# A change to a kernel

A Trainium2 kernel in raw Bass. Each change is traced through the code before it is run; then its result is given, and at the end why.

## The inputs

From the reference program:

~~~python
D_MODEL = 2048
BATCH = 1
SEQ = 256
DEPTH = 1
DEC_BATCH = 8
DEC_SEQ = 4
PAST_LEN = 1024
PAGE_SIZE = 128
HEAD_DIM = 64
D_MIX = D_MODEL
D_ATT = D_MIX // 4
D_SSD = D_MIX // 2
D_LRU = D_MIX - D_ATT - D_SSD
H_ATT = D_ATT // HEAD_DIM
H_SSD = D_SSD // HEAD_DIM
SSD_GROUPS = 2
SSD_STATE = 128
SSD_CHUNK = 128
CONV_W = 4
SSD_CONV_DIM = D_SSD + 2 * SSD_GROUPS * SSD_STATE
LRU_BLOCKS = D_LRU // HEAD_DIM
LRU_BW = D_LRU // LRU_BLOCKS
LRU_C = 8.0
D_FF = ((8 * D_MODEL // 3 + 127) // 128) * 128
Q_BLOCK = 128
RMS_EPS = 1e-6
IN_SIZES = (D_ATT, D_ATT, D_ATT, H_ATT, D_SSD, SSD_CONV_DIM, H_SSD, D_LRU, D_LRU)
N_IN = sum(IN_SIZES)
kernel_name = "hymba_fox_ssd_rglru_macaron_step"
F32 = jnp.float32
~~~

The reference program's inputs, by name, type and shape:

~~~text
x_prompt: float32 [1, 256, 2048]
x_sample: float32 [8, 4, 2048]
cache_k: float32 [1, 80, 128, 8, 64]
cache_v: float32 [1, 80, 128, 8, 64]
cache_logf: float32 [1, 80, 128, 8]
page_table: int32 [8, 8]
state_ssd: float32 [1, 8, 16, 64, 128]
state_ssd_conv: float32 [1, 8, 3, 1536]
state_lru: float32 [1, 8, 512]
state_lru_conv: float32 [1, 8, 3, 512]
ffn1_norm: float32 [1, 2048]
ffn1_w_gate: float32 [1, 2048, 5504]
ffn1_w_up: float32 [1, 2048, 5504]
ffn1_w_down: float32 [1, 5504, 2048]
mix_norm: float32 [1, 2048]
w_in: float32 [1, 2048, 5144]
fox_b_f: float32 [1, 8]
ssd_conv_w: float32 [1, 4, 1536]
ssd_conv_b: float32 [1, 1536]
ssd_dt_bias: float32 [1, 16]
ssd_a_log: float32 [1, 16]
ssd_d: float32 [1, 16]
ssd_norm: float32 [1, 1024]
lru_conv_w: float32 [1, 4, 512]
lru_conv_b: float32 [1, 512]
lru_w_a: float32 [1, 8, 64, 64]
lru_b_a: float32 [1, 512]
lru_w_x: float32 [1, 8, 64, 64]
lru_b_x: float32 [1, 512]
lru_lambda: float32 [1, 512]
w_out: float32 [1, 2048, 2048]
ffn2_norm: float32 [1, 2048]
ffn2_w_gate: float32 [1, 2048, 5504]
ffn2_w_up: float32 [1, 2048, 5504]
ffn2_w_down: float32 [1, 5504, 2048]
final_norm: float32 [2048]
~~~

## The kernel

This version passes the check below. Parts that the changes do not touch are left out, as marked.

~~~python
from contextlib import ExitStack
import numpy as np
import concourse.bass as bass
from concourse import mybir
F32 = mybir.dt.float32
F32R = mybir.dt.float32r
I32 = mybir.dt.int32
ACT = mybir.ActivationFunctionType
ALU = mybir.AluOpType
AX = mybir.AxisListType
P = 128
D = 2048
KT = D // P
NP_, ND, NT = 256, 8, 4
NS = ND * NT
N = NP_ + NS
DFF = 5504
FT = DFF // P
GROUPS = (15, 15, 13)
HG = max(GROUPS)
EPS = 1e-6
H_ATT, H_SSD, HD, ST = 8, 16, 64, 128
PAGE, PAGES = 128, 8
PAST = PAGE * PAGES
POOLP = 80
VRING = 4
SEGW = 3 * P + NS
CW = 4
HC = CW - 1
XBC, DSSD, DLRU = 1536, 1024, 512
XT_, LT_ = XBC // P, DLRU // P
LRU_C = 8.0
O_Q, O_K, O_V, O_F, O_Z = 0, 512, 1024, 1536, 1544
O_XBC, O_DT, O_G, O_U = 2568, 4104, 4120, 4632
BIG = 1.0e30
MIX = 1
IN_TILES, OUT_TILES = 41, 32
LOADS = 4
R_CW, R_CB, R_LW, R_LB, R_BA, R_BX, R_LAM, R_NRM = 0, 48, 60, 76, 80, 84, 88, 92
NPAR = 100
AT = {}
class Plan:
    def __init__(self, nc, at, end):
        self.nc, self.at, self.end = nc, at, end
    def __call__(self, name, shape, dtype=F32):
        size = 4 * int(np.prod(shape[1:]))
        t = self.nc.alloc_sbuf_tensor_at(name, list(shape), dtype, offset=self.at)
        AT[name] = self.at
        self.at += -(-size // 32) * 32
        assert self.at <= self.end, (name, self.at, self.end)
        return t
def build(nc, I, O):
    ctx = ExitStack()
    sems = {}
    def sem(name):
        if name not in sems:
            sems[name] = ctx.enter_context(nc.semaphore(name))
        return sems[name]
# ... lines 59 to 77 left out
    XAT = fixed.at
    xT = fixed("xT", [P, KT, N])
    ARENA = fixed.at
    ffn = Plan(nc, ARENA, SB1)
    h_hi = ffn("h_hi", [P, HG, N], F32R)
    h_lo = ffn("h_lo", [P, HG, N], F32R)
    sg = ffn("sg", [P, 2, N])
    hm = ffn("hm", [P, 2, N])
    fin = Plan(nc, ARENA, SB1)
    mix = Plan(nc, XAT, SB1)
    kpage = mix("kpage", [P, 4, 512])
    qblk = mix("qblk", [P, 4, 4, 32])
    vpage = mix("vpage", [P, VRING, 512])
    kts = mix("kts", [P, 2, 512])
    bias = mix("bias", [P, PAST])
    assert mix.at == AT["vpage"] + 2 * VRING * 2048
    vpages = Plan(nc, AT["vpage"], mix.at)("vpages", [P, 2 * VRING, 512])
    ps = mix("ps", [P, PAST + NS])
    att_o = ps[:, 0:512]
# ... lines 97 to 101 left out
    masks = mix("masks", [P, 2, NS])
    A1 = mix.at
    pid = mix("pid", [1, ND * PAGES], I32)
    lfo = mix("lfo", [P, 3, H_ATT])
# ... lines 106 to 109 left out
    sc48 = mix("sc48", [P, 3, N])
    nat = mix("nat", [P, 3, 144])
    nat_e = mix("nat_e", [P, 48])
    negc = mix("negc", [P, N])
# ... lines 114 to 133 left out
    LATE = mix.at
    xsT = mix("xsT", [P, 12, N])
    attT = mix("attT", [P, 4, N])
    uT = mix("uT", [P, 4, N])
    gT = mix("gT", [P, 4, N])
    pro = Plan(nc, LATE, SB1)
    xnat = pro("xnat", [P, 3, D])
    gnat = pro("gnat", [64, P])
    pnat = pro("pnat", [NPAR, P])
    early = Plan(nc, LATE, SB1)
    lfp = early("lfp", [64, PAGE, H_ATT])
    sfx = early("sfx", [64, H_ATT, PAGE + 1])
    later = early("later", [64, 64])
    hin = Plan(nc, AT["attT"], AT["gnat"])
    histn = hin("histn", [HC * ND, 16 * P])
    h0n = hin("h0n", [ND, DLRU])
    ep = Plan(nc, XAT, A1)
    lru_r = ep("lru_r", [P, 4, N])
    lru_i = ep("lru_i", [P, 4, N])
    assert ep.at <= AT["vpage"]
    ep = Plan(nc, ARENA, A1)
    xsn = ep("xsn", [P, 3, DSSD])
    bnat = ep("bnat", [P, 3, 256])
    cbm = ep("cbm", [P, 2, SEGW])
    zT = ep("zT", [P, 8, N])
    lst = ep("lst", [P, 4, 9])
    lseg = ep("lseg", [P, 2, SEGW])
    mseg = ep("mseg", [P, 2, SEGW])
    sst = ep("sst", [P, 2, 512])
    hout = Plan(nc, AT["vpage"], ARENA)("hout", [P, 2, 512])
    bexp = Plan(nc, AT["xn_hi"] + 4 * 4 * N, AT["xn_lo"])("bexp", [2 * NS, 2, ND, P])
    snew = Plan(nc, AT["sst"], A1)("snew", [P, 2, 512])
    def over(other, name, shape):
        return Plan(nc, AT[other], SB1)(name, shape)
    h0 = Plan(nc, AT["xn_lo"] + 4 * 4 * N, AT["ident"])("h0", [P, 4, 512])
    grs = over("lwa", "grs", [P, 3, 2, N])
    m_hi = Plan(nc, AT["lseg"], A1)("m_hi", [P, 8, N], F32R)
    m_lo = Plan(nc, AT["attT"], AT["gT"])("m_lo", [P, 8, N], F32R)
    h0t = over("gT", "h0t", [P, 2, 512])
    ys = over("uT", "ys", [P, 1024])
    lrs = over("lwa", "lrs", [P, 512])
    gsq = over("xsn", "gsq", [P, 2, NS])
    fin.at += 4 * KT * N
    yT = Plan(nc, AT["xn_hi"], AT["xn_lo"])("yT", [P, KT, N])
    ynat = fin("ynat", [P, 3, D])
    bank = [ctx.enter_context(nc.psum_tensor(f"bank{i}", [P, 512], F32)) for i in range(8)]
    STAT = 7
    seg, at = {}, 0
    for f in range(2):
        for g, n in enumerate(GROUPS):
            for what, m in (("up", 2 * n), ("down", KT)):
                seg[what, f, g] = at
                at += m
        if f == 0 and MIX:
            seg["in"], seg["out"] = at, at + IN_TILES
            at += IN_TILES + OUT_TILES
    FF0 = {(f, g): f * FT + sum(GROUPS[:g]) for f in range(2) for g in range(3)}
    XA0 = {(f, g): (f * 3 + g) * KT + f * MIX * OUT_TILES for f in range(2) for g in range(3)}
    XO0 = 3 * KT
    NORM = {"ffn1": (0, 0, 0), "mix": (1, XO0, 1), "ffn2": (1 + MIX, XA0[1, 0], 2), "final": (2 + MIX, XA0[1, 2] + KT, 3)}
    FN = [NORM["ffn1"][0], NORM["ffn2"][0]]
    def cols(w, k0, nk, c0, width=P):
        rows = w.rearrange("(k p) c -> p k c", p=P)
        return rows[:, k0:k0 + nk, bass.ds(c0, width)]
    def tile_ap(buf, slot, nk):
        return buf[:, slot, 0:nk * P]
    WG = [I["ffn1_w_gate"][0], I["ffn2_w_gate"][0]]
    WU = [I["ffn1_w_up"][0], I["ffn2_w_up"][0]]
    WD = [I["ffn1_w_down"][0], I["ffn2_w_down"][0]]
    IN0, OUT0 = seg["in"], seg["out"]
    T_Q, T_K, T_V, T_X, T_U, T_G, T_Z = 1, 5, 9, 13, 25, 29, 33
    IN_COL = [O_F] + [o + P * j for o, c in ((O_Q, 4), (O_K, 4), (O_V, 4), (O_XBC, 12), (O_U, 4), (O_G, 4), (O_Z, 8))
                      for j in range(c)]
    x_save = nc.dram_tensor("x_save", [P, KT, N], F32, kind="Internal").ap()
    suf_d = nc.dram_tensor("suf_d", [ND, H_ATT, PAST], F32, kind="Internal").ap()
    SC, CS, WDC = 0, 1, 2
    SR = slice(32, 48)
    SX = slice(NS, 2 * NS)
    def sampled(ap):
        return ap.rearrange("p (b t) -> p b t", t=NT)
    def strided(ap, at, *dims):
        return bass.AP(ap.tensor, ap.offset + at, [list(ap.ap[0])] + [list(d) for d in dims])
    def windows(ap, at):
        return strided(ap, at, (HC + NT, ND), (1, NT))
    STEPS = [("in", 0), ("in", 1), ("in", 2), ("gates", 0), ("in", 3), ("gates", 1), ("in", 4), ("gates", 2), ("in", 5)]
    STEPS += [("turn_gates",), ("in", 6), ("lam",), ("in", 7), ("suffix",)]
    STEPS += [("in", t) for t in range(8, T_X + 1)] + [("turn_kv",)]
    tiles = iter(range(T_X + 1, IN_TILES))
    def tile():
        return [("in", next(tiles))]
    for n in range(H_ATT + 2):
        STEPS += [("prompt", n)] + [("keys", n)] * (n < PAGES) + [("keys_end", 0)] * (n == PAGES) + [("max", 0)] * (n > PAGES) + tile()
    STEPS += [("probs", 0)]
    for n in range(PAGES):
        STEPS += [("values", n)] + [("scale", 0)] * (n == PAGES - 1) + [("keys", PAGES + n)] + tile()
    STEPS += [("merge_heads", 0), ("keys_end", 1)] + tile() + [("max", 1)] + tile() + [("probs", 1)]
    for what, pages in (("lru_gates", (8, 9)), ("lru_decay", (10,)), ("lru_scan", (11, 12)), ("lru_out", (13,))):
        STEPS += [(what,)] + [("values", n) for n in pages] + tile()
    STEPS += [("values", 14), ("values", 15), ("scale", 1)] + tile() + [("merge_heads", 1)]
    heads = iter(range(H_SSD + 2))
    def ssd(n):
        return [("ssd", next(heads)) for _ in range(n)]
    STEPS += [("turn_x", b) for b in range(3)] + [("scores",), ("hist", 0), ("hist", 1)] + tile()
    STEPS += [("hist", 2), ("hist", 3)] + ssd(2) + tile()
    STEPS += ssd(2) + [("in", IN_TILES), ("merge", 0)]
    outs = iter(range(KT))
    for n, h in enumerate(heads):
        STEPS += [("ssd", h)] + ([("out", next(outs))] if n % 2 == 0 else [])
    STEPS += [("decay_x",), ("out", next(outs)), ("state", 0), ("state", 1)]
    for u in range(2 * ND + 1):
        STEPS += [("unit", u)] + ([("out", next(outs))] if u in (2, 6, 10) else [])
        STEPS += [("gate_prompt", u // 2) if u % 2 == 0 else ("sum_prompt", u // 2)] * (u < 2 * ND)
    rest = [("out", n) for n in outs]
    STEPS += [("carry",)] + rest[0:1]
    for n in range(4):
        STEPS += [("groups", n)] + rest[1 + n:2 + n if n < 3 else None]
    JOB = {}
    for step in STEPS:
        what, i = step[0], step[-1]
        names = {"suffix": [("later",)], "turn_gates": [("nat",), ("dec",)],
                 "turn_kv": [(x, b) for b in range(3) for x in "kv"],
                 "keys": [("kt", u) for u in range(4 * i, 4 * i + 4)] if what == "keys" else [],
                 "probs": [("pt", i, q) for q in range(3)], "merge_heads": [("heads", i)],
                 "lru_gates": [(x, c) for c in range(4) for x in ("r", "i")],
                 "hist": [("hist", i)], "lru_out": [("lru_state",)],
                 "turn_x": [("x", i, 0), ("x", i, 1), ("b", i)], "scores": [("cb", 0), ("cb", 1)],
                 "state": [("state", i)], "carry": [("ys",)], "groups": [("mean",)] if i == 0 else []}.get(what, [])
        if what == "prompt":
            names = [("sc", i)] * (i < H_ATT) + [("p", i - 1)] * (1 <= i <= H_ATT) \
                + [("pv", i - 2)] * (i >= 2)
        if what == "ssd":
            names = [("acs", i)] * (i < H_SSD) + [("y", (i - 3) // 2)] * (i >= 3 and i % 2)
        if what == "unit":
            names = ([("ht", i)] if i < 2 * ND else []) + ([("up", i - 1)] if i else [])
        for name in names:
            JOB[name] = len(JOB)
    def page_of(u):
        return (u // 32 * 4 + u % 4) * PAGES + u % 32 // 4
    def key_slot(r):
        return kts[:, r, :] if r < 2 else kvn[:, r - 2, 0:512]
    def value_slot(u):
        w = u - 32
        if w < 0:
            return u % VRING, u // VRING + 1
        slot = w % (2 * VRING)
        return slot, w // (2 * VRING) + 1 + (32 // VRING if slot < VRING else 0)
    def in_bank(t):
        return bank[t % 2 if t else 4]
    def side(*name):
        return bank[5 + JOB[name] % 3]
    def claim(pe, *name):
        j = JOB[name]
        if j >= 3:
            pe.wait_ge(sem(f"side_read{j % 3}"), j // 3)
        return side(*name)
    def side_done(*name):
        return sem(f"side_done{JOB[name] % 3}")
    def side_read(*name):
        return sem(f"side_read{JOB[name] % 3}")
    def take(eng, *name):
        eng.wait_ge(side_done(*name), JOB[name] // 3 + 1)
        return side(*name)
    def copied(eng, *name):
        eng.wait_ge(side_read(*name), JOB[name] // 3 + 1)
    def h0_of(name, u):
        t = I[name] if name in I else O[name]
        return t[0, 4 * (u % 2):4 * (u % 2) + 4, u // 2 * 2:u // 2 * 2 + 2].rearrange("b e p n -> (e p) b n")
    def copies(ap, n):
        return ap.unsqueeze(1).to_broadcast([ap.shape[0], n, ap.shape[1]])
    def copied_rows(b):
        return P if b < 2 else 2 * NS
    def seg_slot(h):
        return mseg[:, h % 3, :] if h % 3 < 2 else mseg3[:]
    def spread(ap, n):
        return ap.unsqueeze(2).to_broadcast([ap.shape[0], ap.shape[1], n])
    def back(ap):
        step, n = ap.ap[-1]
        return bass.AP(ap.tensor, ap.offset + step * (n - 1), [list(d) for d in ap.ap[:-1]] + [[-step, n]])
    def rows_of(blk):
        return P if blk < 2 else NS
    def toks(blk):
        return slice(blk * P, blk * P + rows_of(blk))
    PAIRS = ((slice(0, NP_), 0, slice(0, NP_)), (slice(NP_, 3 * P), 1, slice(P, NP_)),
             (slice(3 * P, SEGW), 2, slice(NP_, N)))
    block = ctx.enter_context(nc.Block())
    @block.sync
    def _(sp):
# ... lines 321 to 323 left out
        def load(base, it4, j, src, nk):
            i = base + j + it4
            if not isinstance(i, int) or i >= LOADS:
                sp.wait_ge(sem("lo_done"), i - LOADS + 1)
            elif i == 1:
                sp.wait_ge(sem("x_loaded1"), 16)
            elif i:
                sp.wait_ge(sem(f"raw_ready{i - 1}"), 16)
            slot = (base + j) % LOADS
            sp.dma_start(tile_ap(wraw, slot, nk).rearrange("p (k c) -> p k c", k=nk), src)\
                .then_inc(sem(f"raw_ready{slot}"), 16)
        for f in range(2):
# ... lines 336 to 351 left out
            if f == 0 and MIX:
# ... lines 353 to 360 left out
                def load_out(part, it4, j):
                    slot = (OUT0 + j) % LOADS
                    sp.wait_ge(sem("lo_done"), it4 + (OUT0 + part * KT + j - LOADS + 1))
                    for a, q in enumerate(((0, 3), (1, 2))[part]):
                        sp.dma_start(wraw[:, slot, a * 512:(a + 1) * 512].rearrange("p (k c) -> p k c", k=4),
                                     wo[:, q, :, bass.ds(it4 * P + j * P, P)])\
                            .then_inc(sem(f"wo_half{slot}" if a else f"raw_ready{slot}"), 16)
                def load_mix(n):
                    if n < IN_TILES:
                        load(IN0, 0, n, cols(win, 0, KT, IN_COL[n], P), KT)
                    else:
                        n -= IN_TILES
                        load_out(n // KT, 0, n % KT)
                def load_page(buf, slot, name, u):
                    at = page_of(u)
                    page = sp.value_load(pid[0:1, at:at + 1], min_val=0, max_val=POOLP - 1)
                    sp.dma_start(buf[:, slot, :],
                                 I[name][0].rearrange("n s h d -> (n s) (h d)")[bass.ds(page * PAGE, PAGE), :])\
                        .then_inc(sem(f"{name}_loaded{slot}"), 16)
                def value_page_free(u):
                    w = u - 32
                    if 4 <= w < 8:
                        sp.wait_ge(sem("scores_read"), 2)
                    elif w >= 8:
                        sp.wait_ge(sem("vpage_used"), u - 2 * VRING + 1)
                    elif u >= VRING:
                        sp.wait_ge(sem("vpage_used"), u - VRING + 1)
                def load_h0(u):
                    sp.dma_start(h0[:, u % 4, :].rearrange("q (j n) -> q j n", j=4), h0_of("state_ssd", u))\
                        .then_inc(sem(f"h0_loaded{u % 4}"), 16)
                AHEAD = LOADS - 1
# ... lines 392 to 446 left out
        for q in range(2):
            sp.wait_ge(sem(f"hist_stored{q}"), 64)
            sp.wait_ge(sem(f"snew_stored{q}"), 16 * ND)
        sp.wait_ge(sem("lru_stored"), 16 * 2)
        sp.wait_ge(sem("state_stored"), 16 * 2)
    @block.gpsimd
    def _(pool):
# ... lines 454 to 502 left out
        def sum_square(n, k):
            pool.wait_ge(sem("squared"), n * KT + k + 1)
            if isinstance(k, int) and k == 0:
                if n:
                    pool.wait_ge(sem("stat_ready"), n)
                pool.tensor_copy(ssum[:], sq[:, 0, :]).then_inc(sem("summed"), 1)
            else:
                raise AssertionError
        def sum_rest(n, k, odd):
            pool.wait_ge(sem("squared"), n * KT + k + 1)
            pool.wait_ge(sem("summed"), n * KT + k)
            pool.tensor_tensor(ssum[:], ssum[:], sq[:, odd, :], ALU.add).then_inc(sem("summed"), 1)
        def sums(n):
            sum_square(n, 0)
            sum_rest(n, 1, 1)
            with pool.Fori(1, KT // 2) as it:
                sum_rest(n, it * 2, 0)
                sum_rest(n, it * 2 + 1, 1)
# ... lines 521 to 555 left out
        KO, VO = [O["k_prompt"][0, 0], O["k_sample"][0]], [O["v_prompt"][0, 0], O["v_sample"][0]]
        for step in STEPS:
# ... lines 558 to 588 left out
            elif what == "lru_out":
                copied(pool, "lru_state")
                pool.dma_start(O["lru_state_prompt"][0], lrs[0:1, :]).then_inc(sem("lru_stored"), 16)
                pool.dma_start(O["lru_state_sample"][0], lrs[1:1 + ND, :]).then_inc(sem("lru_stored"), 16)
            elif what == "state":
                copied(pool, "state", i)
                pool.dma_start(O["ssd_state_prompt"][0, 0, 8 * i:8 * i + 8].rearrange("(j e) p n -> (e p) j n", e=2),
                               sst[:, i, :].rearrange("q (j n) -> q j n", j=4)).then_inc(sem("state_stored"), 16)
            elif what == "ssd" and 1 <= i <= H_SSD:
                h = i - 1
# ... lines 599 to 609 left out
    def _(pe):
# ... lines 611 to 643 left out
        def stat(n):
            pe.wait_ge(sem("summed"), (n + 1) * KT)
            pe.matmul(bank[STAT][:, 0:N], ones[:], ssum[:], start=True, stop=True).then_inc(sem("stat_ready"), 1)
        def products(out, slot, k, nk, rhs_hi, rhs_lo):
            hi = whi[:, slot, k * P:(k + 1) * P]
            lo = wlo[:, slot, k * P:(k + 1) * P]
            pe.matmul(out, hi, rhs_hi, start=k == 0, stop=False)
            pe.matmul(out, lo, rhs_hi, start=False, stop=False)
            return pe.matmul(out, hi, rhs_lo, start=False, stop=k == nk - 1)
        def up_pair(f, base, it4, m, first_norm):
            for j in range(2):
                i = base + it4 + 2 * m + j
                pe.wait_ge(sem("lo_done"), i + 1)
                for k in range(KT):
                    if first_norm and j == 0:
                        pe.wait_ge(sem("xn_ready"), FN[f] * KT + k + 1)
                    last = products(bank[(base + 2 * m + j) % 4][:, 0:N], (base + j) % 2, k, KT,
                                    xn_hi[:, k, :], xn_lo[:, k, :])
                last.then_inc(sem("w_used"), 1)
                if first_norm and j == 1 - f:
                    stat(FN[f])
        def mix_tensor():
            def one_row(rows, r, n=P):
                return ident[rows, r:r + 1].to_broadcast([rows.stop - rows.start, n])
            def turn(out, src, n=P):
                return pe.transpose(out, src, ident[0:n, 0:n])
            def turn_copies(out, src, many, n=P):
                if many == 1:
                    return turn(out, src, n)
                for r in range(many):
                    m = pe.matmul(out[r * NS:(r + 1) * NS, :], src, ident[0:n, 0:n], start=True, stop=True)
                return m
            def in_tile(t):
                i = IN0 + t
                pe.wait_ge(sem("lo_done"), i + 1)
                if t >= 3:
                    pe.wait_ge(sem("in_taken"), t - 1)
                for k in range(KT):
                    if t == 0:
                        pe.wait_ge(sem("xn_ready"), KT + k + 1)
                    last = products(in_bank(t)[:, 0:N], i % 2, k, KT, xn_hi[:, k, :], xn_lo[:, k, :])
                last.then_inc(sem("w_used"), 1)
                if t == 0:
                    stat(1)
            def prompt_pv(h):
                to = claim(pe, "pv", h)[(h % 2) * HD:(h % 2 + 1) * HD, :]
                at = (h % 2) * 384
                v = slice(512 + h * HD, 512 + (h + 1) * HD)
                copied(pe, "p", h)
                pe.matmul(to[:, 0:P], kvn[:, 0, v], pts[:, at:at + P], start=True, stop=True)
                pe.matmul(to[:, P:NP_], kvn[:, 0, v], pts[:, at + P:at + NP_], start=True, stop=False)
                m = pe.matmul(to[:, P:NP_], kvn[:, 1, v], pts[:, at + NP_:at + 384], start=False, stop=True)
                m.then_inc(side_done("pv", h), 1)
# ... lines 697 to 739 left out
            for step in STEPS:
# ... lines 741 to 749 left out
                elif what == "turn_gates":
                    to = claim(pe, "nat")
                    pe.wait_ge(sem("decay_ready"), 1)
                    for b in range(3):
                        for pl in range(3):
                            src = sc48[0:48, pl, toks(b)]
                            turn_copies(to[:, b * 144 + pl * 48:b * 144 + pl * 48 + 48], src, 1 if b < 2 else 2, 48)
                    turn_copies(to[:, 432:480], e48[0:48, :], 4, 48).then_inc(side_done("nat"), 1)
                    to = claim(pe, "dec")
                    for j in range(8):
# ... lines 760 to 898 left out
                elif what == "state":
                    to = claim(pe, "state", i)
                    pe.wait_ge(sem("xw_ready"), 1)
                    for j in range(4):
                        c = 4 * i + j
                        for b in range(2):
                            m = pe.matmul(to[:, j * P:(j + 1) * P], xsn[:, b, c * P:(c + 1) * P], bnat[:, b, i * ST:(i + 1) * ST],
                                          start=b == 0, stop=b == 1)
                    m.then_inc(side_done("state", i), 1)
                elif what == "unit":
                    if i < 2 * ND:
# ... lines 910 to 914 left out
                    if i:
# ... lines 916 to 922 left out
                        for q in range(4):
                            m = pe.matmul(bank[2 + c // 4][NS * q:NS * (q + 1), c % 4 * P:(c % 4 + 1) * P],
                                          cpad[:, c // 4, b0 + q, :], h0t[:, u % 2, q * P:(q + 1) * P],
                                          start=b0 == 0, stop=b0 > 0)
                        m.then_inc(sem("h0t_used"), 1)
                elif what == "carry":
                    to = claim(pe, "ys")
# ... lines 930 to 1004 left out
    def _(act):
# ... lines 1006 to 1010 left out
        rows = ((R_CW, I["ssd_conv_w"][0].rearrange("w (c p) -> (w c) p", p=P)),
                (R_CB, I["ssd_conv_b"][0].rearrange("(c p) -> c p", p=P)),
                (R_LW, I["lru_conv_w"][0].rearrange("w (c p) -> (w c) p", p=P)),
                (R_LB, I["lru_conv_b"][0].rearrange("(c p) -> c p", p=P)),
                (R_BA, I["lru_b_a"][0].rearrange("(c p) -> c p", p=P)),
                (R_BX, I["lru_b_x"][0].rearrange("(c p) -> c p", p=P)),
                (R_LAM, I["lru_lambda"][0].rearrange("(c p) -> c p", p=P)),
                (R_NRM, I["ssd_norm"][0].rearrange("(c p) -> c p", p=P)))
        for r, src in rows:
            act.dma_start(pnat[r:r + src.shape[0], :], src).then_inc(sem("params_loaded"), 16)
        def square(n, k, odd, wait_pool):
            if wait_pool:
                act.wait_ge(sem("summed"), n * KT + k - 1)
            act.activation(sq[:, odd, :], xT[:, bass.ds(k, 1), :].rearrange("p o t -> p (o t)"), ACT.Square)\
                .then_inc(sem("squared"), 1)
        def hi(base, it4, j, nk):
            i = base + it4 + j
            slot = (base + j) % LOADS
            act.wait_ge(sem(f"raw_ready{slot}"), 16 * ((base + j) // LOADS + 1) + it4 * 4)
            if not isinstance(i, int) or i >= 2:
                act.wait_ge(sem("w_used"), i - 1)
            act.copy(tile_ap(whi, (base + j) % 2, nk), tile_ap(wraw, slot, nk)).then_inc(sem("hi_done"), 1)
# ... lines 1033 to 1041 left out
        def silu(ff, par):
            act.wait_ge(sem("scaled"), ff + 1)
            act.activation(sg[:, par, :], sg[:, par, :], ACT.Silu).then_inc(sem("silu_done"), 1)
        def root(n):
            act.wait_ge(sem("mean_ready"), n + 1)
            act.activation(rs[:, 1, :], rs[:, 0, :], ACT.Ln).then_inc(sem("root_step"), 1)
            act.wait_ge(sem("root_step"), 2 * n + 1)
            act.activation(rs[:, 1, :], rs[:, 1, :], ACT.Exp, scale=-0.5).then_inc(sem("root_step"), 1)
        def round_x(n, k):
            act.activation(xn_hi[:, bass.ds(k, 1), :].rearrange("p o t -> p (o t)"),
                           xT[:, bass.ds(k, 1), :].rearrange("p o t -> p (o t)"), ACT.Copy,
                           scale=gains[:, n, bass.ds(k, 1)]).then_inc(sem("xhi_ready"), 1)
        X_DONE = [0, XO0, XO0 + OUT_TILES, XA0[1, 2] + KT]
        def finish_x(n, k, odd, wait_pool):
            if wait_pool:
                act.wait_ge(sem("summed"), n * KT + k - 1)
            act.wait_ge(sem("x_added"), k + (X_DONE[n] - KT + 1))
            if n < 3:
                round_x(n, k)
            square(n, k, odd, False)
        def mix_scalar():
            def hi_mix(n):
                if n < IN_TILES:
                    hi(IN0, 0, n, KT)
                else:
                    n -= IN_TILES
                    act.wait_ge(sem(f"wo_half{(OUT0 + n) % LOADS}"), 16 * (n // 4 + 1))
                    hi(OUT0, 0, n, 8)
# ... lines 1070 to 1072 left out
            for step in STEPS:
# ... lines 1074 to 1106 left out
                elif what == "prompt":
                    if i < H_ATT:
                        act.wait_ge(sem("fox_max"), i + 1)
                        for b, c in enumerate((slice(0, P), slice(P, 384))):
                            w = ps[:, (i % 2) * 384 + c.start:(i % 2) * 384 + c.stop]
                            n = 2 * (i % 2) + b
# ... lines 1113 to 1170 left out
                elif what == "lru_out":
                    act.wait_ge(sem("in_taken"), T_Z)
                    act.activation(gT[:], gT[:], ACT.Gelu_apprx_tanh).then_inc(sem("g_ready"), 1)
                elif what == "merge":
                    act.wait_ge(sem("w_used"), IN0 + IN_TILES)
                    copied(act, "heads", 1)
                    act.copy(xn_hi[:, 0:4, :], attT[:]).then_inc(sem("m_rounded"), 1)
                    act.wait_ge(sem("lru_done"), 1)
                    act.copy(xn_hi[:, 12:16, :], gT[:]).then_inc(sem("m_rounded"), 1)
                elif what == "ssd":
                    if i < H_SSD:
                        copied(act, "acs", i)
                        w, s = lseg[:, i % 2, 0:3 * P], lseg[0:NS, i % 2, 3 * P:]
                        act.activation(w, w, ACT.Exp)
                        act.activation(s, s, ACT.Exp).then_inc(sem("lseg_exp"), 1)
                elif what == "out":
                    hi_mix(IN_TILES + i + 1)
                elif what == "state":
                    src = take(act, "state", i)
                    act.copy(sst[:, i, :], src[:, :]).then_inc(side_read("state", i), 1)
                elif what == "unit" and i < 2 * ND:
                    src = take(act, "ht", i)
                    if i >= 2:
                        act.wait_ge(sem("h0t_used"), i - 1)
                    act.copy(h0t[:, i % 2, :], src[:, :]).then_inc(side_read("ht", i), 1)
                elif what == "gate_prompt":
                    act.wait_ge(sem("gated_y"), i + 1)
                    act.activation(zT[:, i, 0:NP_], xsT[:, i, 0:NP_], ACT.Square).then_inc(sem("y_squared"), 1)
                elif what == "carry":
                    act.wait_ge(sem("gated_y"), 9)
                    act.activation(zT[:, :, NP_:N], xsT[:, 0:8, NP_:N], ACT.Square).then_inc(sem("y_squared"), 1)
                elif step == ("groups", 0):
                    copied(act, "mean")
                    act.activation(grs[:, 1], grs[:, 0], ACT.Ln).then_inc(sem("groot_step"), 1)
                    act.wait_ge(sem("groot_step"), 1)
                    act.activation(grs[:, 1], grs[:, 1], ACT.Exp, scale=-0.5).then_inc(sem("groot_step"), 1)
                elif step == ("groups", 2):
                    for q in range(2):
                        act.wait_ge(sem(f"snew_stored{q}"), 16 * ND)
# ... lines 1210 to 1272 left out
        for kg in range(4):
            for b in range(3):
                t = 3 * kg + b
                if t % 2:
                    rows = P if b < 2 else NS
                    act.wait_ge(sem("y_turned"), t + 1)
                    act.wait_ge(sem("newton"), 16)
                    act.activation(ynat[0:rows, b, kg * 512:(kg + 1) * 512], bank[t % 7][0:rows, :], ACT.Copy,
                                   scale=rs[0:rows, 2, b:b + 1]).then_inc(sem("y_ready2"), 1)
    @block.vector
    def _(dve):
# ... lines 1284 to 1306 left out
        def scale_y(k, added):
            dve.wait_ge(sem("x_added"), added)
            dve.tensor_scalar(yT[:, bass.ds(k, 1), :].rearrange("p o t -> p (o t)"),
                              xT[:, bass.ds(k, 1), :].rearrange("p o t -> p (o t)"), gains[:, 3, bass.ds(k, 1)], None,
                              ALU.mult).then_inc(sem("y_gained"), 1)
        def split_x(n, k):
            dve.wait_ge(sem("xhi_ready"), n * KT + k + 1)
            dve.scalar_tensor_tensor(out=xn_lo[:, bass.ds(k, 1), :].rearrange("p o t -> p (o t)"),
                                     in0=xT[:, bass.ds(k, 1), :].rearrange("p o t -> p (o t)"),
                                     scalar=gains[:, n, bass.ds(k, 1)],
                                     in1=xn_hi[:, bass.ds(k, 1), :].rearrange("p o t -> p (o t)").bitcast(F32),
                                     op0=ALU.mult, op1=ALU.subtract).then_inc(sem("xn_ready"), 1)
        def lo(base, it4, j, nk):
            i = base + it4 + j
            dve.wait_ge(sem("hi_done"), i + 1)
            s = (base + j) % 2
            dve.tensor_tensor(tile_ap(wlo, s, nk), tile_ap(wraw, (base + j) % LOADS, nk),
                              tile_ap(whi, s, nk).bitcast(F32), ALU.subtract).then_inc(sem("lo_done"), 1)
        def pre(i, bk, ff, par):
            dve.wait_ge(sem("w_used"), i + 1)
            if not isinstance(ff, int) or ff >= 2:
                dve.wait_ge(sem("gated"), ff - 1)
            dve.tensor_tensor(sg[:, par, :], bank[bk][:, 0:N], rs[:, 2, :], ALU.mult).then_inc(sem("scaled"), 1)
# ... lines 1330 to 1344 left out
        def add_x(i, bk, n_add, before, k, scale):
            dve.wait_ge(sem("w_used"), i + 1)
            if before is not None:
                dve.wait_ge(sem("x_added"), before)
            xk = xT[:, bass.ds(k, 1), :].rearrange("p o t -> p (o t)")
            dve.scalar_tensor_tensor(out=xk, in0=bank[bk][:, 0:N], scalar=scale, in1=xk, op0=ALU.mult,
                                     op1=ALU.add).then_inc(sem("x_added"), 1)
        class Chain:
            n = 0
            def __call__(self, instruction):
                instruction.then_inc(sem("chain"), 1)
                self.n += 1
                dve.wait_ge(sem("chain"), self.n)
        chain = Chain()
        def absolute(e, v):
            dve.scalar_tensor_tensor(out=e, in0=v, scalar=-1.0, in1=v, op0=ALU.mult, op1=ALU.max)\
                .then_inc(sem("abs_ready"), 1)
        def softplus(v, e, s, p, q, nth):
            softplus_start(e, s, p, q, nth)
            softplus_end(v, s, p, q)
        def softplus_start(e, s, p, q, nth):
            dve.wait_ge(sem("exp_ready"), nth)
            chain(dve.tensor_scalar(s, e, 2.0, None, ALU.add))
            chain(dve.reciprocal(s, s))
            chain(dve.tensor_tensor(s, s, e, ALU.mult))
            chain(dve.tensor_tensor(p, s, s, ALU.mult))
            chain(dve.tensor_scalar(q, p, 1.0 / 17, None, ALU.mult))
        def softplus_end(v, s, p, q):
            for c in range(15, 1, -2):
                chain(dve.scalar_tensor_tensor(out=q, in0=q, scalar=1.0 / c, in1=p, op0=ALU.add, op1=ALU.mult))
            chain(dve.scalar_tensor_tensor(out=q, in0=q, scalar=1.0, in1=s, op0=ALU.add, op1=ALU.mult))
            chain(dve.tensor_scalar(v, v, 0.0, None, ALU.max))
            chain(dve.scalar_tensor_tensor(out=v, in0=q, scalar=2.0, in1=v, op0=ALU.mult, op1=ALU.add))
# ... lines 1378 to 1383 left out
        def keep_histories():
            dve.wait_ge(sem("hist_turned"), 1)
            dve.tensor_copy(params[:], bank[6][:, 0:NPAR])
            dve.tensor_copy(histT[:].rearrange("p c h -> p (c h)"), bank[4][:, 0:384])
            dve.tensor_copy(h0T[:].rearrange("p c b -> p (c b)"), bank[4][:, 384:416])
            dve.tensor_copy(masks[:].rearrange("p g (b t) -> p (g b) t", t=NT),
                            bank[4][:, 416:420].unsqueeze(1).to_broadcast([P, 2 * ND, NT])).then_inc(sem("masks_step"), 1)
        def out_add(n, part):
            dve.wait_ge(sem("w_used"), OUT0 + part * KT + n + 1)
            if part:
                dve.wait_ge(sem("x_added"), XO0 + n + 1)
            elif n == 0:
                dve.wait_ge(sem("x_back"), 16)
            dve.tensor_tensor(xT[:, n, :], xT[:, n, :], bank[n % 2][:, 0:N], ALU.add).then_inc(sem("x_added"), 1)
        def mix_vector():
# ... lines 1399 to 1448 left out
            def lo_mix(n):
                if n < IN_TILES:
                    lo(IN0, 0, n, KT)
                else:
                    lo(OUT0, 0, n - IN_TILES, 8)
# ... lines 1454 to 1457 left out
            for step in STEPS:
# ... lines 1459 to 1479 left out
                elif what == "lam":
# ... lines 1481 to 1483 left out
                    chain(dve.tensor_scalar(lam[:, 0, :], lam[:, 0, :], LRU_C, None, ALU.mult))
                    dve.tensor_scalar(lam[:, 2, :], lam[:, 0, :], -1.0, None, ALU.mult).then_inc(sem("lam_ready"), 1)
                elif step == ("gates", 0):
                    dve.wait_ge(sem("in_taken"), 1)
# ... lines 1488 to 1491 left out
                elif what == "gates":
# ... lines 1493 to 1497 left out
                    dve.tensor_tensor(sampled(wd[:, NP_:N]), strided(cs, NP_ + NT - 1, (NT, ND), (0, NT)),
                                      sampled(cs[:, NP_:N]), ALU.subtract).then_inc(sem("sums_ready"), 1)
                    dve.tensor_scalar(negc[0:72, :], cs, -1.0, None, ALU.mult).then_inc(sem("negc_ready"), 1)
                    dve.wait_ge(sem("tables_ready"), 1)
                    dve.tensor_copy(cshl[SR, :], cs[SR, :]).then_inc(sem("cshl_ready"), 1)
# ... lines 1503 to 1505 left out
                elif what == "turn_gates":
# ... lines 1507 to 1511 left out
                    dve.tensor_copy(nat_e[:], src[:, 432:480])
                    dve.tensor_copy(nat[0:2 * NS, 2, :], src[0:2 * NS, 288:432]).then_inc(side_read("nat"), 1)
                    src = take(dve, "dec")
                    dve.tensor_copy(dec[:].rearrange("p j b -> p (j b)"), src[:, 0:64]).then_inc(side_read("dec"), 1)
# ... lines 1516 to 1560 left out
                elif what == "max":
# ... lines 1562 to 1565 left out
                    for c in range(2):
                        cs = slice(c * 512, (c + 1) * 512)
                        dve.tensor_tensor(ps[:, cs], bank[2 + c][:, :], bias[:, cs], ALU.add)
                    dve.tensor_tensor(ps[:, PAST:PAST + NS], bank[4][:, 0:NS], masks[:, i, :], ALU.add)\
# ... lines 1570 to 1575 left out
                elif what == "scale":
                    dve.wait_ge(sem("sample_pv"), i + 1)
                    dve.tensor_scalar(att_o, bank[4][:, :], rr[:, 0:1], None, ALU.mult).then_inc(sem("att_o_ready"), 1)
                elif what == "merge_heads":
                    src = take(dve, "heads", i)
                    for e in range(2):
                        half = slice(e * HD, (e + 1) * HD)
                        m = dve.tensor_copy(strided(attT[half], NP_ + 16 * i, (N, 4), (NT, 4), (1, NT)),
                                            strided(src[half, :], NT * e, (P + 2 * NT, 4), (32, 4), (1, NT)))
# ... lines 1585 to 1611 left out
                elif what == "lru_out":
# ... lines 1613 to 1615 left out
                    dve.wait_ge(sem("g_ready"), 1)
                    dve.tensor_tensor(gT[:], gT[:], lru_r[:], ALU.mult).then_inc(sem("lru_done"), 1)
                elif what == "turn_x":
                    n = copied_rows(i)
                    for half in range(2):
                        src = take(dve, "x", i, half)
                        dve.tensor_tensor(xsn[0:n, i, half * 512:(half + 1) * 512].rearrange("p (h c) -> p h c", c=HD),
                                          src[0:n, :].rearrange("p (h c) -> p h c", c=HD),
                                          spread(nat[0:n, i, 32 + 8 * half:40 + 8 * half], HD), ALU.mult)\
                            .then_inc(side_read("x", i, half), 1)
                    src = take(dve, "b", i)
                    dve.tensor_copy(bnat[0:n, i, :], src[0:n, 0:256]).then_inc(side_read("b", i), 1)
                elif what == "scores":
                    dve.tensor_copy(strided(cpad[:], 0, (ND * NS, 2), (NS + NT, ND), (1, NT)),
                                    strided(xsT[:, 10, :], NP_, (N, 2), (NT, ND), (1, NT)))
                    for g in range(2):
                        src = take(dve, "cb", g)
                        dve.tensor_tensor(cbm[:, g, 0:3 * P], src[:, 0:3 * P], tri[:], ALU.mult)
                        dve.tensor_tensor(cbm[0:NS, g, 3 * P:], src[0:NS, 3 * P:SEGW], tris[0:NS, :], ALU.mult)\
                            .then_inc(side_read("cb", g), 1)
                elif what == "merge":
# ... lines 1637 to 1639 left out
                    dve.wait_ge(sem("m_rounded"), 2)
                    dve.tensor_tensor(xn_lo[:, 12:16, :], gT[:], xn_hi[:, 12:16, :].bitcast(F32), ALU.subtract)\
                        .then_inc(sem("merged"), 4)
                elif what == "ssd":
                    if i < H_SSD:
                        src = take(dve, "acs", i)
                        if i >= 2:
                            dve.wait_ge(sem("mseg_ready"), i - 1)
                        for cs, kb, q in PAIRS:
                            n = rows_of(kb)
                            m = dve.tensor_scalar(lseg[0:n, i % 2, cs], src[0:n, q], nat[0:n, kb, 48 + 32 + i:48 + 33 + i], 0.0,
                                                  ALU.subtract, ALU.min)
                        m.then_inc(side_read("acs", i), 1)
                    if i >= 3 and i % 2:
                        j = (i - 3) // 2
                        src = take(dve, "y", j)
                        dve.scalar_tensor_tensor(out=xsT[:, j, :], in0=xsT[:, j, :], scalar=dcol[:, j:j + 1],
                                                 in1=src[:, 0:N], op0=ALU.mult, op1=ALU.add).then_inc(side_read("y", j), 1)
                elif what == "out":
                    if i:
                        out_add(i - 1, 0)
                    lo_mix(IN_TILES + i + 1)
                elif what == "decay_x":
                    for b, rows in ((0, slice(0, P)), (1, slice(0, P)), (2, SX)):
                        xv = xsn[rows, b, :].rearrange("p (h c) -> p h c", c=HD)
                        m = dve.tensor_tensor(xv, xv, spread(nat[rows, b, 96 + 32:96 + 48], HD), ALU.mult)
                    m.then_inc(sem("xw_ready"), 1)
                    for g in range(2):
                        dve.tensor_tensor(bexp[SX, g, :, :], copies(bnat[SX, 2, g * ST:(g + 1) * ST], ND),
                                          spread(bmask[SX, :], ST), ALU.mult).then_inc(sem("bexp_ready"), 1)
                elif what == "unit":
                    if i:
                        u = i - 1
                        src = take(dve, "up", u)
                        if u >= 2:
                            dve.wait_ge(sem(f"snew_stored{u % 2}"), 16 * (u // 2))
                        else:
                            dve.wait_ge(sem("state_stored"), 32)
                        for j in range(4):
                            cs = slice(j * P, (j + 1) * P)
                            m = dve.scalar_tensor_tensor(out=snew[:, u % 2, cs], in0=h0[:, u % 4, cs],
                                                         scalar=dec[:, u // 2, 4 * (u % 2) + j:4 * (u % 2) + j + 1],
                                                         in1=src[:, cs],
                                                         op0=ALU.mult, op1=ALU.add)
                        m.then_inc(side_read("up", u), 1)
                elif what == "carry":
                    dve.wait_ge(sem("h0t_used"), 2 * ND)
                    for g in range(2):
                        dve.tensor_tensor(ys[:, g * 512:(g + 1) * 512].rearrange("p (h c) -> p h c", c=HD),
                                          bank[2 + g][:, :].rearrange("p (h c) -> p h c", c=HD),
                                          spread(nat_e[:, 32 + 8 * g:40 + 8 * g], HD), ALU.mult).then_inc(sem("ys_ready"), 1)
                    src = take(dve, "ys")
                    dve.tensor_tensor(xsT[:, 0:8, NP_:N], xsT[:, 0:8, NP_:N],
                                      src[:, 0:8 * NS].rearrange("p (j t) -> p j t", t=NS), ALU.add)\
                        .then_inc(side_read("ys"), 1)
                    copied(dve, "ys")
                    dve.tensor_tensor(xsT[:, 0:8, NP_:N], xsT[:, 0:8, NP_:N], zT[:, :, NP_:N], ALU.mult)\
                        .then_inc(sem("gated_y"), 1)
                    dve.wait_ge(sem("y_squared"), 9)
                    dve.tensor_reduce(gsq[:], zT[:, :, NP_:N].rearrange("p (g j) t -> p g t j", g=2), AX.X, ALU.add)\
                        .then_inc(sem("gsq_ready"), 1)
                elif what == "gate_prompt":
                    if i == 0:
                        dve.wait_ge(sem("z_silu"), 2)
                    dve.tensor_tensor(xsT[:, i, 0:NP_], xsT[:, i, 0:NP_], zT[:, i, 0:NP_], ALU.mult)\
                        .then_inc(sem("gated_y"), 1)
                elif step == ("groups", 0):
                    v, y, z = (grs[:, c] for c in range(3))
                    dve.wait_ge(sem("prompt_mean"), 8)
                    dve.tensor_scalar(v[:, :, 0:NP_], bank[4][:, :].rearrange("p (g t) -> p g t", g=2), 1.0 / 512, EPS,
                                      ALU.mult, ALU.add)
                    src = take(dve, "mean")
                    dve.tensor_scalar(v[:, :, NP_:N], src[:, 0:2 * NS].rearrange("p (g t) -> p g t", g=2), 1.0 / 512, EPS,
                                      ALU.mult, ALU.add).then_inc(side_read("mean"), 1)
                elif step == ("groups", 1):
                    dve.wait_ge(sem("groot_step"), 2)
                    chain(dve.tensor_tensor(z, y, y, ALU.mult))
                    chain(dve.tensor_tensor(z, z, v, ALU.mult))
                    chain(dve.tensor_scalar(z, z, -0.5, 1.5, ALU.mult, ALU.add))
                    chain(dve.tensor_tensor(z, z, y, ALU.mult))
                elif step == ("groups", 2):
                    for g in range(2):
                        for j in range(4 * g, 4 * g + 4):
                            m = dve.scalar_tensor_tensor(out=zT[:, j, :], in0=xsT[:, j, :],
                                                         scalar=params[:, R_NRM + j:R_NRM + j + 1], in1=z[:, g, :],
                                                         op0=ALU.mult, op1=ALU.mult)
                        m.then_inc(sem("yn_done"), 1)
                elif step == ("groups", 3):
                    for g in range(2):
                        dve.wait_ge(sem("m_rounded"), g + 3)
# ... lines 1730 to 1744 left out
        for f in range(2):
# ... lines 1746 to 1751 left out
            for g, n in enumerate(GROUPS):
                base, ff0, xa0 = seg["up", f, g], FF0[f, g], XA0[f, g]
                for m in range(3):
# ... lines 1755 to 1759 left out
                    elif g:
                        add_x(i - 1, (i - 1) % 4, 0, xa0 - KT if xa0 - KT > 0 else None, KT - 1, 0.5)
                    elif f:
                        out_add(KT - 1, 1)
# ... lines 1764 to 1791 left out
                for j in range(4):
# ... lines 1793 to 1795 left out
                    else:
                        add_x(base + j - 1, (base + j - 1) % 4, 0, xa0 - KT + j if g or f else None, j - 1, 0.5)
                        if g == 2:
                            if f:
# ... lines 1800 to 1824 left out
_OUTS = {
# ... lines 1826 to 1833 left out
_INS = ["x_prompt", "x_sample", "cache_k", "cache_v", "cache_logf", "page_table", "state_ssd", "state_ssd_conv",
# ... lines 1835 to 1838 left out
def kernel(**inputs):
    import concourse.bacc as _bacc
    from concourse.bass_utils import run_bass_kernel_spmd as _run
    nc = _bacc.Bacc("TRN2", target_bir_lowering=False, num_devices=1, dynamic_dma_scratch_size=4096)
    arrays = {k: np.ascontiguousarray(inputs[k]) for k in _INS}
    I = {k: nc.dram_tensor(k, a.shape, mybir.dt.from_np(a.dtype), kind="ExternalInput").ap() for k, a in arrays.items()}
    O = {k: nc.dram_tensor("out_" + k, shape, F32, kind="ExternalOutput").ap() for k, shape in _OUTS.items()}
    build(nc, I, O)
    r = _run(nc, [arrays], core_ids=[0])
    return tuple(r.results[0]["out_" + k] for k in _OUTS)
~~~

## The check

Each version is built for the chip and then run in the instruction-level simulator with its race detector on. The run must end, and the outputs must be finite and agree with the reference within bounds. A version can fail by a data race, a semaphore race, a deadlock, NaN or inf, wrong values, a read of memory that it has not written, or a refusal by the build. The simulator fills memory that was never written with NaN and refuses most reads of bytes that still belong to an earlier tile.

## Change 1, to the kernel above

~~~diff
--- before.py
+++ after.py
@@ -159,10 +159,9 @@
     lst = ep("lst", [P, 4, 9])
     lseg = ep("lseg", [P, 2, SEGW])
     mseg = ep("mseg", [P, 2, SEGW])
-    sst = ep("sst", [P, 2, 512])
+    snew = ep("snew", [P, 2, 512])
     hout = Plan(nc, AT["vpage"], ARENA)("hout", [P, 2, 512])
     bexp = Plan(nc, AT["xn_hi"] + 4 * 4 * N, AT["xn_lo"])("bexp", [2 * NS, 2, ND, P])
-    snew = Plan(nc, AT["sst"], A1)("snew", [P, 2, 512])
     def over(other, name, shape):
         return Plan(nc, AT[other], SB1)(name, shape)
     h0 = Plan(nc, AT["xn_lo"] + 4 * 4 * N, AT["ident"])("h0", [P, 4, 512])
@@ -170,6 +169,7 @@
     m_hi = Plan(nc, AT["lseg"], A1)("m_hi", [P, 8, N], F32R)
     m_lo = Plan(nc, AT["attT"], AT["gT"])("m_lo", [P, 8, N], F32R)
     h0t = over("gT", "h0t", [P, 2, 512])
+    sst = over("gT", "sst", [P, 2, 512])
     ys = over("uT", "ys", [P, 1024])
     lrs = over("lwa", "lrs", [P, 512])
     gsq = over("xsn", "gsq", [P, 2, NS])
@@ -237,16 +237,18 @@
     STEPS += [("hist", 2), ("hist", 3)] + ssd(2) + tile()
     STEPS += ssd(2) + [("in", IN_TILES), ("merge", 0)]
     outs = iter(range(KT))
+    units = iter(range(2 * ND + 1))
+    def out(n=1):
+        return [("out", next(outs)) for _ in range(n)]
+    STEPS += [("decay_s",)]
     for n, h in enumerate(heads):
-        STEPS += [("ssd", h)] + ([("out", next(outs))] if n % 2 == 0 else [])
-    STEPS += [("decay_x",), ("out", next(outs)), ("state", 0), ("state", 1)]
-    for u in range(2 * ND + 1):
-        STEPS += [("unit", u)] + ([("out", next(outs))] if u in (2, 6, 10) else [])
-        STEPS += [("gate_prompt", u // 2) if u % 2 == 0 else ("sum_prompt", u // 2)] * (u < 2 * ND)
-    rest = [("out", n) for n in outs]
-    STEPS += [("carry",)] + rest[0:1]
-    for n in range(4):
-        STEPS += [("groups", n)] + rest[1 + n:2 + n if n < 3 else None]
+        j, odd = h // 2 - 2, h % 2
+        STEPS += [("ssd", h), ("unit", next(units)), ("sum_prompt" if odd else "gate_prompt", j)]
+        STEPS += out() if n % 3 != 2 else []
+    for u, more in zip(units, ([("gate_prompt", 7)], [("sum_prompt", 7)] + out(), [])):
+        STEPS += [("unit", u)] + more
+    STEPS += [("carry",)] + out() + [("groups", 0), ("decay_x",)] + out() + [("groups", 1)] + out() + [("groups", 2)] + out()
+    STEPS += [("state", 0), ("state", 1), ("groups", 3)] + out()
     JOB = {}
     for step in STEPS:
         what, i = step[0], step[-1]
@@ -1187,6 +1189,7 @@
                     hi_mix(IN_TILES + i + 1)
                 elif what == "state":
                     src = take(act, "state", i)
+                    act.wait_ge(sem("h0t_used"), 2 * ND)
                     act.copy(sst[:, i, :], src[:, :]).then_inc(side_read("state", i), 1)
                 elif what == "unit" and i < 2 * ND:
                     src = take(act, "ht", i)
@@ -1660,10 +1663,13 @@
                         out_add(i - 1, 0)
                     lo_mix(IN_TILES + i + 1)
                 elif what == "decay_x":
-                    for b, rows in ((0, slice(0, P)), (1, slice(0, P)), (2, SX)):
-                        xv = xsn[rows, b, :].rearrange("p (h c) -> p h c", c=HD)
-                        m = dve.tensor_tensor(xv, xv, spread(nat[rows, b, 96 + 32:96 + 48], HD), ALU.mult)
+                    for b in range(2):
+                        xv = xsn[:, b, :].rearrange("p (h c) -> p h c", c=HD)
+                        m = dve.tensor_tensor(xv, xv, spread(nat[:, b, 96 + 32:96 + 48], HD), ALU.mult)
                     m.then_inc(sem("xw_ready"), 1)
+                elif what == "decay_s":
+                    xv = xsn[SX, 2, :].rearrange("p (h c) -> p h c", c=HD)
+                    dve.tensor_tensor(xv, xv, spread(nat[SX, 2, 96 + 32:96 + 48], HD), ALU.mult)
                     for g in range(2):
                         dve.tensor_tensor(bexp[SX, g, :, :], copies(bnat[SX, 2, g * ST:(g + 1) * ST], ND),
                                           spread(bmask[SX, :], ST), ALU.mult).then_inc(sem("bexp_ready"), 1)
@@ -1673,8 +1679,6 @@
                         src = take(dve, "up", u)
                         if u >= 2:
                             dve.wait_ge(sem(f"snew_stored{u % 2}"), 16 * (u // 2))
-                        else:
-                            dve.wait_ge(sem("state_stored"), 32)
                         for j in range(4):
                             cs = slice(j * P, (j + 1) * P)
                             m = dve.scalar_tensor_tensor(out=snew[:, u % 2, cs], in0=h0[:, u % 4, cs],
@@ -1706,6 +1710,7 @@
                 elif step == ("groups", 0):
                     v, y, z = (grs[:, c] for c in range(3))
                     dve.wait_ge(sem("prompt_mean"), 8)
+                    dve.wait_ge(sem("lru_stored"), 32)
                     dve.tensor_scalar(v[:, :, 0:NP_], bank[4][:, :].rearrange("p (g t) -> p g t", g=2), 1.0 / 512, EPS,
                                       ALU.mult, ALU.add)
                     src = take(dve, "mean")
~~~

### Trace

1. Hunks in order.
 - `snew` now takes the `ep` slot that `sst` had, and its separate `Plan(nc, AT["sst"], A1)` goes.
 - `sst` becomes an overlay of `gT`.
 - STEPS is rebuilt: `decay_s` follows `merge`, and units 0..13 and prompt gates and sums run among heads 4..17. `decay_x` moves after `("groups", 0)`, and the two `state` steps move to just before `("groups", 3)`.
 - ACT `state` gains `wait_ge(sem("h0t_used"), 2 * ND)`.
 - DVE `decay_x` keeps xsn blocks 0 and 1; `decay_s` takes block 2 and `bexp`.
 - The DVE unit step loses its `state_stored` wait.
 - `groups 0` gains `lru_stored` 32.

2. Iterators. `ssd(2)` twice uses heads 0..3, leaving 4..17, so n runs 0..13. `j = h // 2 - 2` is 0 at heads 4 and 5, 3 at heads 10 and 11, and 6 at heads 16 and 17. Units 0..13 are drawn there. The `zip` then gives 14, 15, 16 with gate 7, sum 7 and nothing. The condition `n % 3 != 2` gives 10 outs; one more comes in the zip, and one each after carry, groups 0 (after decay_x), 1, 2 and 3: 16 = KT. Every index appears once.

3. Does gate j run after y j? y_j is read at head 2j+3 and gate j comes at head 2j+4. For j = 3 the jobs run y3 = b, ht = b+1, up = b+2, acs10 = b+3. The claim of acs10 waits for `side_read` of y3, and DVE takes acs10 before gate 3, so the write is ordered before the read. For j = 0 the merge steps lie between and acs4 is only one job later than y0. `dve.wait_ge(sem("z_silu"), 2)` stands there, and its increments sit in left-out lines. Nothing printed shows a fault.

4. `snew` address. `ep("snew", ...)` lies where `sst` lay, with the same 4096 bytes, so `m_hi` (9216 bytes from `lseg`) overlaps the same 2560 bytes of it. ACT `groups 2` still waits for `snew_stored` before `m_hi` is written. The removed `state_stored` wait protected `sst` at that address; `sst` has left it, so the removal loses nothing there.

5. `sst` on `gT`: is `h0t` still live? Both take 4096 bytes of gT's 4608. PE increments `h0t_used` on the last matmul of each up unit, reaching 16 after unit 15. ACT waits for 16 before writing `sst`, which closes the overlap with `h0t`. The pool DMA may still be reading `sst` when ffn2 starts. ffn buffers take 17280 + 17280 + 2304 + 2304 = 39168 bytes from ARENA, and `ynat` ends at ARENA + 18432 + 24576 = 43008. The `ep` plan needs A1 to be at least ARENA + 38816, and gT lies beyond A1 plus xsT, attT, uT and the small tables, more than 29000 bytes further. No later printed buffer reaches it, and SP ends on `state_stored` 32.

6. `h0t` on `gT`: can ACT write h0t[0] while DVE `merge` still reads gT? ACT at head 4 runs `copied(act, "acs", 4)`. DVE makes that increment after its merge instruction, and the Trainium skill's PSUM page calls VectorE's queue strict FIFO, with engine increments firing on completion. Unit 0's copy follows on ACT. Closed.

7. `decay_s` and the units. `bexp` covers xn_hi chunks 4 to just past 11 (8192 / 1152 = 7.11 chunks), below chunk 12 where the merged gT goes. DVE has passed `m_rounded` 2, and ACT passed `w_used` for all in tiles before that. `bexp_ready` follows the block 2 scaling on the same queue. The up matmuls' own waits are left out. All operands are SBUF on partitions 32:64, including `nat[SX, 2, ...]`, which `turn_gates` fills for 64 rows.

8. `lru_stored` 32: two pool DMAs of 16 each, issued at `lru_out`, long before. `grs` overlays `lrs` on `lwa`, and the new wait orders it. No cycle follows.

9. `xw_ready` moves late. Its printed waiter is PE `state`, now after `decay_x` in every engine's step order. DVE reaches `decay_x` after taking "mean", which PE produces in groups 0 before any state. No cycle in the printed lines.

10. Does xsn still hold x when `decay_x` and `state` use it? The kernel has `gsq = over("xsn", "gsq", [P, 2, NS])`: 2 × 32 × 4 = 256 bytes at AT["xsn"], that is xsn[:, 0, 0:64], block 0 of head 0. The diff leaves this line alone. DVE `carry` writes it: `dve.tensor_reduce(gsq[:], zT[:, :, NP_:N]...)`. In the old order both states had read xsn before carry. Now the order is carry, groups 0, `decay_x`, ..., `state 0`.

11. Does anything rewrite xsn between? Printed writers are `turn_x` (before head 0), `decay_s` (block 2, partitions 32:64) and `decay_x`, which multiplies in place. So `decay_x` multiplies the 64 columns of squared sums by head 0's decay. PE `state 0`, at j = 0, b = 0, then uses `xsn[:, 0, 0:128]` as stationary operand, whose first 64 columns come from gsq. The result goes to rows 0..63 of `to[:, 0:P]`, then through `sst` to head 0 of `ssd_state_prompt`.

12. Is this a race instead? gsq is written on DVE. Its consumer, the "mean" sum, completes before DVE's `take(dve, "mean")` in groups 0, and `decay_x` follows. `carry` waits for `h0t_used` and the "ys" job, after PE's head matmuls on xsn. `state` waits for `xw_ready`. Every access is ordered, and the wrong bytes are finite and written, so neither the detector nor the NaN fill objects.

13. Size of the error. Block 0's 128 tokens of head 0 carry gated squared sums in place of x·dt. How much survives depends on head 0's decay across block 1, which the printed inputs do not give. Very strong decay could hide it. Blocks 1 and the other heads remain right.

14. Forecast: the address moves and their waits hold in the printed lines. The fault met is the xsn overlay: `gsq` is now written before the last use of xsn[:, 0, 0:64]. It occurs on every schedule and should show as finite wrong values in head 0 of the prompt's SSD state. The remaining doubt is decay masking and the left-out unit lines.

Verdict before the run: it gives wrong values (chance of passing: 14 in 100).

### Result

The version read memory that it had not written, or went out of bounds.

~~~text
RuntimeError: Attempt to read data for sbuf tensor xsn_128 (id: 85) accessed memory that's potentially conflicting with
  - gsq_146 (line 47, 
~~~

## Trying a fix

Step 10 found this fault: the refused read of `xsn_128` meets bytes now held by `gsq_146`; the message is cut after "line 47,". A repair needs 256 bytes dead by `carry`. `xsn` block 2 qualifies, since `decay_x` and `state` read only blocks 0 and 1.

~~~diff
--- before.py
+++ after.py
@@ -173,5 +173,5 @@
     ys = over("uT", "ys", [P, 1024])
     lrs = over("lwa", "lrs", [P, 512])
-    gsq = over("xsn", "gsq", [P, 2, NS])
+    gsq = Plan(nc, AT["xsn"] + 4 * 2 * DSSD, AT["bnat"])("gsq", [P, 2, NS])
     fin.at += 4 * KT * N
     yT = Plan(nc, AT["xn_hi"], AT["xn_lo"])("yT", [P, KT, N])
~~~

`gsq` now starts 8192 bytes into `xsn`, at block 2, and its 256 bytes end before `bnat`. Before writing it, DVE has taken the last "y" and "up" jobs and passed `h0t_used` 16, so the block's printed uses are over; the PE unit lines that read it are left out. No space is added. The remaining risk is a second fault after `decay_x`, such as one in the late `state` steps, that the refusal hid. Chance of passing: 85 in 100.

The patched version passed the check.

The run confirms that, with `gsq` at `xsn` block 2, the refused read is gone and the check finds no second fault behind it; the patched version was not run on a chip. The patch cures the fault: `xsn[:, 0, 0:64]` keeps head 0's x until `decay_x` and `state 0` have read it. It adds no wait and gives up nothing of the change. That block 2 is free rests partly on left-out PE unit lines.

## Why change 1 failed

The rule comes from the check's text: most reads under one tensor's name of bytes that belong to another, here because `gsq` was written over them last, are refused, ordered or not. Before the change, `decay_x` and both `state` steps stood ahead of `carry`, whose wait for `h0t_used` followed PE work queued behind the state matmuls, so those bytes were dead. A chip would be harmed too: by the code, squared sums enter `ssd_state_prompt`; the size of the error was not run.

The trace in hindsight. Steps 10 and 11 found the overlay, the write in `carry` and the later reads. Step 12 went wrong in naming the failure: "Every access is ordered, and the wrong bytes are finite and written, so neither the detector nor the NaN fill objects." It considered the race detector and the NaN fill only. The check also "refuses most reads of bytes that still belong to an earlier tile", and `xsn` and `gsq` are two separate allocations that share bytes, with `gsq` the last writer of them. Setting `dve.tensor_reduce(gsq[:], ...)` beside the read `dve.tensor_tensor(xv, xv, ...)` under the name `xsn` would have shown a refusal before any output exists to compare.

Step 13's doubt that strong decay could hide the error therefore had no bearing on this run, because the read itself is stopped. Step 14 repeated the wrong class. The sums recounted in steps 2, 4, 5, 7 and 10 hold.

To carry over. When a reordering moves the last reads of a buffer later, list each tensor laid over its bytes and check that none is written on the bytes read between the buffer's own write of them and those reads. If one is, a chip reads the other tensor's values, and this check refuses most reads under the old name even when every access is ordered and the bytes are finite.
